# A change to a kernel

A Trainium2 kernel in Tile for eight cores. Each change is traced through the code before it is run; then its result is given, and at the end why.

## The inputs

From the reference program:

~~~python
D_MODEL = 2048
BATCH = 1
SEQ = 256
DEPTH = 2
W_CONV = D_MODEL // 2
HEAD_DIM = 64
N_Q_HEADS = (D_MODEL // 2) // HEAD_DIM
N_KV_HEADS = N_Q_HEADS // 4
GQA_GROUP = N_Q_HEADS // N_KV_HEADS
W_ATT = N_Q_HEADS * HEAD_DIM
W_KV = N_KV_HEADS * HEAD_DIM
W_MIX = W_CONV + W_ATT
IN_SPLITS = [W_CONV, W_CONV, W_CONV, W_ATT, W_KV, W_KV, W_ATT]
W_IN = sum(IN_SPLITS)
CONV_WIDTH = 31
CONV_PAD = CONV_WIDTH // 2
WINDOW = 128
BLK = 128
NUM_BUCKETS = 32
MAX_DISTANCE = 128
PLE_DIM = 256
EPS = 1e-6
NEG = -1e30
kernel_name = "hybrid_conv_swa_parallel_encoder"
_drawn_inputs = setup_float32
def setup_float32(seed: int = 0) -> dict:
    key = jax.random.key(0)
    ks = jax.random.split(key, 16)
    f32 = jnp.float32
    nrm = lambda k, shp, s: (jax.random.normal(k, shp, f32) * s)
    return {
        "x": nrm(ks[0], (BATCH, SEQ, D_MODEL), 1.0),
        "p": nrm(ks[1], (DEPTH, BATCH, SEQ, PLE_DIM), 1.0),
        "norm_g": 1.0 + nrm(ks[2], (DEPTH, D_MODEL), 0.02),
        "w_in": nrm(ks[3], (DEPTH, D_MODEL, W_IN), D_MODEL ** -0.5),
        "conv_w": nrm(ks[4], (DEPTH, CONV_WIDTH, W_CONV), CONV_WIDTH ** -0.5),
        "conv_b": nrm(ks[5], (DEPTH, W_CONV), 0.02),
        "cln_g": 1.0 + nrm(ks[6], (DEPTH, W_CONV), 0.02),
        "cln_b": nrm(ks[7], (DEPTH, W_CONV), 0.02),
        "sink": nrm(ks[8], (DEPTH, N_Q_HEADS), 0.5),
        "rel_bias": nrm(ks[9], (NUM_BUCKETS, N_Q_HEADS), 0.5),
        "w_out": nrm(ks[10], (DEPTH, W_MIX, D_MODEL), W_MIX ** -0.5),
        "w_pe": nrm(ks[11], (DEPTH, PLE_DIM, D_MODEL), PLE_DIM ** -0.5),
        "pe_g": 1.0 + nrm(ks[12], (DEPTH, D_MODEL), 0.02),
        "w_pg": nrm(ks[13], (DEPTH, D_MODEL, D_MODEL), D_MODEL ** -0.5),
        "final_g": 1.0 + nrm(ks[14], (D_MODEL,), 0.02),
    }
def setup_float32(seed=0):
    import zlib
    import numpy as np
    out = dict(_drawn_inputs(seed))
    spreads = {}
    factors = {'norm_g': 6.237,
     'conv_b': 4.911,
     'cln_g': 8.0,
     'cln_b': 8.0,
     'sink': 8.0,
     'pe_g': 23.48,
     'final_g': 7.728}
    for name, (base, spread) in spreads.items():
        noise = np.random.default_rng([zlib.crc32(name.encode()), seed]).standard_normal(out[name].shape)
        drawn = base * np.exp(spread * noise) if base else spread * noise
        out[name] = __import__('jax').numpy.asarray(drawn.astype(out[name].dtype))
    for name, factor in factors.items():
        out[name] = (out[name] * factor).astype(out[name].dtype)
    return out
def setup_inputs():
    return {k: jnp.asarray(v).astype(jnp.bfloat16) for k, v in setup_float32(0).items()}
~~~

## The kernel

This version passes the check below. Parts that the changes do not touch are left out, as marked.

~~~python
import numpy as np
import concourse.bass as bass
from concourse import mybir
from concourse.replica_groups import get_hbm_peer
BF = mybir.dt.bfloat16
F32 = mybir.dt.float32
FH = mybir.dt.float16
ALU = mybir.AluOpType
ACT = mybir.ActivationFunctionType
AX = mybir.AxisListType
ENG = mybir.EngineType
EPS = 1e-6
TAPS = (25, 24)
NEG = -1e30
SEG_OFF = {"val": 0, "glu": 1024, "z": 2048, "q": 3072, "k": 4096, "v": 4352, "bz": 4608}
SLOT = {"glu": 0, "val": 256, "q": 512, "bz": 768, "z": 1024, "k": 1280, "v": 1344}
def input_shard_spec():
    return {}
def _bucket_table():
    rel = np.arange(512) - 255
    half, max_exact = 16, 8
    ret = (rel > 0).astype(np.int32) * half
    n = np.abs(rel)
    large = max_exact + (np.log(np.maximum(n, 1) / max_exact) / np.log(128 / max_exact)
                         * (half - max_exact)).astype(np.int32)
# ... lines 26 to 32 left out
def kernel(tc, ins, outs):
    with tc.manual_schedule(engines={ENG.PE, ENG.DVE, ENG.Activation, ENG.SP, ENG.Pool}):
        _kernel(tc, ins, outs)
def _kernel(tc, ins, outs):
    nc = tc.nc
    sp = nc.sync
    V, A, P, T = nc.vector, nc.scalar, nc.gpsimd, nc.tensor
    out = outs[0]
    x, p = ins["x"], ins["p"]
    with tc.sbuf_pool(name="sb", bufs=1) as sb, tc.psum_pool(name="ps", bufs=8) as pp, \
            tc.tile_pool(name="dr", bufs=1, space=bass.MemoryType.DRAM) as dr:
        def ps(shape=(128, 512), dtype=F32):
            return pp.tile(list(shape), dtype, name="ps", tag="ps")
        def new(nm, shape, dt=F32, tag=None):
            return sb.tile(list(shape), dt, name=nm, tag=tag or nm)
        pt = new("pt", [128, 4, 256], BF)
        rng = new("rng", [16, 128], BF)
        A.dma_start(out=rng[:], in_=ins["norm_g"][0].rearrange("(k c) -> k c", c=128))
# ... lines 51 to 58 left out
        A.dma_start(out=xh[:, 1, :], in_=x[0, 128:256, bass.ds(aeven * 1024, 1024)])
        L2 = range(2)
        xr1 = [[new(f"xr1_{l}{i}", [128, 256], FH) for i in L2] for l in L2]
        xr2 = [new(f"xr2_{l}", [128, 2, 256], F32) for l in L2]
        xr3 = [new(f"xr3_{l}", [128, 256], FH) for l in L2]
        xr4 = [new(f"xr4_{l}", [128, 256], FH) for l in L2]
        mixA = [[new(f"mixA{l}{t}", [128, 8, 128], FH) for t in L2] for l in L2]
# ... lines 66 to 78 left out
        A.activation(out=warm[:], in_=wz[:, 0:1], func=ACT.Tanh)
# ... lines 80 to 84 left out
        V.tensor_copy(out=idb[:], in_=idf[:])
# ... lines 86 to 90 left out
        def load(out_, in_, depth=None):
            d = sp.dma_start(out=out_, in_=in_)
            if depth and len(chain) >= depth:
                tc.add_manual_dep(d.ins, chain[-depth].ins.name,
                                  mybir.DependencyInfo(mybir.DependencyClass.Sync, mybir.DependencyReason.DATA),
                                  reason="bound the loads queued ahead of an exchange")
            chain.append(d)
        win = [new(f"win{l}", [128, 8, 1408], BF, tag=f"win{l}") for l in L2]
        def load_win(l, seg, parts=1, depth=None, only=None):
            w = 64 if seg in "kv" else 256
            src = ins["w_in"][l].rearrange("(k p) c -> p k c", p=128)
            cs = bass.ds(pair * w + SEG_OFF[seg], w)
            n = 8 // parts
            for i in range(parts) if only is None else [only]:
                if l == 0:
                    s_ = src[:, bass.ds(par * 8 + i * n, n), cs]
                else:
                    s_ = ins["w_in"][l].rearrange("(r j p) c -> p r j c", p=128, j=2)[:, i * n:(i + 1) * n, bass.ds(par, 1), cs]
                    s_ = s_.rearrange("p r j c -> p (r j) c")
                load(win[l][:, i * n:(i + 1) * n, SLOT[seg]:SLOT[seg] + w], s_, depth)
# ... lines 111 to 139 left out
        V.tensor_copy(out=idh[:], in_=idf[:])
        idb2 = new("idb2", [128, 128], BF)
        V.tensor_scalar(out=idb2[:], in0=idf[:], scalar1=0.5, scalar2=None, op0=ALU.mult)
# ... lines 143 to 152 left out
        V.tensor_copy(out=selK[:, 64:128], in_=idb[:, 0:64])
        V.tensor_copy(out=selV[:], in_=idb[:, 64:128])
        with tc.collective(replica_groups=[list(range(8))], shared_outs=shared, sems=39) as cc:
            sems = list(cc.sems)
            def gather(dst, src, repeat="R p f -> S p R f", rearrange=None):
                s = sems.pop(0)
                inc = cc.remote_dma_broadcast_einops(dst[:], src, remote_sem=s, repeat=repeat if not rearrange else None,
                                                     rearrange=rearrange)
                cc.wait_inc(s, inc, acquire=[dst[:]])
            def swap(dst, src):
                s = sems.pop(0)
                for arm in tc.SwitchCoreId([ENG.Pool], n=128):
                    peer = get_hbm_peer(arm.pa)
                    cc.remote_dma(dst[:], src[:], remote_sem=s, pid=peer.peer_pid, routing_id=peer.peer_routing_id,
                                  dma_engine_mask=peer.peer_dma_mask)
                cc.wait_inc(s, 16, acquire=[dst[:]])
            def rsqrt_cols(nm, ssum, n, scale):
                tmp = new(nm + "_t", [128, n])
                V.tensor_scalar(out=tmp[:], in0=ssum, scalar1=scale, scalar2=EPS, op0=ALU.mult, op1=ALU.add)
                dst = new(nm, [128, n])
                P.tensor_tensor(out=dst[:], in0=tmp[:], in1=mhalf[:, 0:n], op=ALU.pow)
                return dst
            def rowcast(bc, src, ident):
                for i in range(src.shape[1]):
                    T.matmul(bc[:, 128 * i:128 * i + 128], lhsT=src[:, i:i + 1].broadcast_to([128, 128]), rhs=ident[:],
                             start=True, stop=True)
            def rowcast2(bc, nm, src):
                hi, lo = new(nm + "_hi", [128, 2], BF), new(nm + "_lo", [128, 2], BF)
                V.tensor_copy(out=hi[:], in_=src)
                V.tensor_tensor(out=lo[:], in0=src, in1=hi[:], op=ALU.subtract)
                for i in L2:
                    for term in (hi, lo):
                        T.matmul(bc[:, 128 * i:128 * i + 128], lhsT=term[:, i:i + 1].broadcast_to([128, 128]), rhs=idb2[:],
                                 start=term is hi, stop=term is lo)
            def fill(dst, n):
                for _ in range(n):
                    T.matmul(dst[:], lhsT=wz[:, 0:128], rhs=wz[:, 0:dst.shape[1]], start=True, stop=True)
# ... lines 190 to 195 left out
            def x_stat(t):
                junk = new(f"junk{t}", [128, 1024], BF, tag="junk")
                return A.activation(out=junk[:], in_=xh[:, t, :], func=ACT.Square, accum_out=xss[:, t:t + 1])
# ... lines 199 to 211 left out
            def load_ccw():
                tp = ps((128, 64), BF)
                T.transpose(tp[:, 0:62], rcw[:], idb[0:62, 0:62])
                V.tensor_copy(out=ccw[:], in_=tp[:, 0:62])
                V.tensor_copy(out=ccwf[:], in_=tp[:, 0:62])
            def build_diag(l):
                d = new(f"diag{l}", [128, 31, 128], BF, tag="diag")
                diag.append(d)
                if l == 1:
                    act_taps(1, 0, 15)
                    return
                for a, b in ((0, 8), (8, 16), (16, 24)):
                    diag_taps(0, a, b)
            def act_taps(l, a, b):
                for k in range(a, b):
                    A.activation(out=diag[l][:, k, :], in_=idb[:], func=ACT.Copy, scale=ccwf[:, 31 * l + k:31 * l + k + 1])
            def diag_taps(l, a, b):
                V.tensor_tensor(out=diag[l][:, a:b, :], in0=idb[:].unsqueeze(1).broadcast_to([128, b - a, 128]),
                                in1=ccw[:, 31 * l + a:31 * l + b].unsqueeze(2).broadcast_to([128, b - a, 128]), op=ALU.mult)
# ... lines 231 to 233 left out
            def load_cols():
                tp = ps((128, 128), BF)
                T.transpose(tp[:], rows[:], idb[:])
                V.tensor_copy(out=cols[:], in_=tp[:, 0:16])
# ... lines 238 to 242 left out
            def side_bias():
                for hh in L2:
                    tp = ps()
                    T.matmul(tp[:], lhsT=rb[:, hh:hh + 1].broadcast_to([33, 128]), rhs=bt[:], start=True, stop=True)
                    ts = new(f"ts{hh}", [128, 512], BF)
                    A.copy(out=ts[:], in_=tp[:])
                    td = dr.tile([128, 512], BF, name=f"td{hh}")
                    tds.append((td, ts))
            def side_store(g):
                gated(lambda: [load(td[:], ts[:]) for td, ts in tds], g)
            def side_read():
                for hh in L2:
                    tt = new(f"toep{hh}", [128, 384], BF)
                    d = tds[hh][0][:]
                    sp.dma_start(out=tt[:], in_=bass.AP(tensor=d.tensor, offset=d.offset + 127, ap=[[511, 128], [1, 384]]))
                    toep.append(tt)
            def load_e():
                load(pt[:], p.rearrange("l b (t p) c -> p (l b t) c", p=128))
                load(wpe[:], ins["w_pe"].rearrange("l (k p) c -> p (l k) c", p=128)[:, :, bass.ds(pid * 256, 256)])
            def load_wo(l_, ks):
                load_sq(wout[l_], ins["w_out"][l_], ks)
            def load_wg(l_, ks):
                load_sq(wpg[l_], ins["w_pg"][l_], ks)
            def load_xo():
                load(xo[:], x[0].rearrange("(t p) c -> p t c", p=128)[:, :, bass.ds(pid * 256, 256)])
            def load_tail():
                sp.dma_start(out=pegr[:], in_=ins["pe_g"][1:2, cs256].broadcast_to([128, 256]))
                sp.dma_start(out=fgr[:], in_=ins["final_g"][cs256].unsqueeze(0).broadcast_to([128, 256]))
            wout = [new("wo0", [128, 16, 256], BF)]
            wpg = [new("wg0", [128, 16, 256], BF)]
            def load_sq(dst, src, order, depth=3):
                for k in order:
                    load(dst[:, k:k + 4, :],
                         src.rearrange("(k p) c -> p k c", p=128)[:, k:k + 4, bass.ds(pid * 256, 256)], depth)
            def gated(fn, inst):
                n = len(chain)
                fn()
                tc.add_manual_dep(chain[n].ins, inst.ins.name,
                                  mybir.DependencyInfo(mybir.DependencyClass.Sync, mybir.DependencyReason.DATA),
                                  reason="keep the DMA queues free for exchanges")
# ... lines 283 to 287 left out
            def load_h():
                tp = ps((128, 512), BF)
                for j in L2:
                    for t in L2:
                        T.transpose(tp[:, 256 * j + 128 * t:256 * j + 128 * t + 128], xo[:, t, 128 * j:128 * j + 128], idb[:])
                A.copy(out=h[:].rearrange("p j c -> p (j c)"), in_=tp[:])
            def e_tr(tp, a, b):
                for i in range(a, b):
                    for t in L2:
                        T.transpose(tp[:, 256 * i + 128 * t:256 * i + 128 * t + 128],
                                    pt[:, 2 * (i // 2) + t, 128 * (i % 2):128 * (i % 2) + 128], idb[:])
# ... lines 299 to 310 left out
            def e_out(ep):
                v3 = [e_[:].rearrange("p (j c) -> p j c", j=2) for e_ in ep]
                A.activation(out=esq[:, 0:2, :], in_=v3[0], func=ACT.Square)
                for t in L2:
                    A.activation(out=esq[:, 2 + t, :], in_=ep[1][:, 256 * t:256 * t + 256], func=ACT.Square,
                                 accum_out=est[:, 2 + t:3 + t])
            def e_copy(ep):
                for i, e_ in enumerate(ep):
                    V.tensor_copy(out=eT[:, 2 * i:2 * i + 2, :], in_=e_[:].rearrange("p (j c) -> p j c", j=2))
            def e_stat(estp):
                for t in L2:
                    for j in L2:
                        T.matmul(estp[:, t:t + 1], lhsT=esq[:, j, 128 * t:128 * t + 128],
                                 rhs=onesb[:], start=j == 0, stop=j == 1)
            def e_send(estp):
                g = V.tensor_copy(out=est[:, 0:2], in_=estp)
                gated(lambda: load_win(1, "glu", 2, 3, 0), g)
                gather(est_all, est[:])
            def e_rstd(c):
                ess, est_ = new(f"ess{c}", [128, 2]), new(f"est_{c}", [128, 2])
                o = slice(2 * c, 2 * c + 2)
                V.tensor_reduce(out=ess[:], in_=est_all[:, :, o].rearrange("p r f -> p f r"), axis=AX.X, op=ALU.add)
                V.tensor_scalar(out=est_[:], in0=ess[:], scalar1=1.0 / 2048, scalar2=EPS, op0=ALU.mult, op1=ALU.add)
                P.tensor_tensor(out=re[:, o], in0=est_[:], in1=mhalf[:, 0:2], op=ALU.pow)
            pegh = new("pegh", [128, 256])
            def e_scale0(ebc):
                for j in L2:
                    V.scalar_tensor_tensor(out=eh[:, j, :], in0=eT[:, j, :], scalar=cols[:, 6 + j:7 + j],
                                           in1=ebc[:], op0=ALU.mult, op1=ALU.mult)
            def e_scale1():
                V.tensor_scalar(out=pegh[:], in0=pegr[:], scalar1=0.5, scalar2=None, op0=ALU.mult)
                for t in L2:
                    V.scalar_tensor_tensor(out=eh[:, 2 + t, :], in0=eT[:, 2 + t, :], scalar=re[:, 2 + t:3 + t],
                                           in1=pegh[:], op0=ALU.mult, op1=ALU.mult)
            rx = None
            for l in L2:
                def rhs(k, t):
                    if l == 0:
                        return hT[:, k, :]
                    return he[t][:, k, :]
                TS = [None] if l == 0 else [0, 1]
                def part(acc, base, o, t):
                    dst = acc[:, base:base + 256] if t is None else acc[:, base + 128 * t:base + 128 * t + 128]
                    for k in range(8):
                        T.matmul(dst, lhsT=win[l][:, k, o:o + 128], rhs=rhs(k, t), start=k == 0, stop=k == 7)
                def pair_part(acc, s):
                    for t in TS:
                        for c in L2:
                            part(acc, 256 * c, SLOT[s] + 128 * c, t)
                def own(acc):
                    return acc[:, bass.ds(vpar * 256, 256)]
                def theirs(acc):
                    return acc[:, bass.ds(apar, 256)]
                def tile_(nm, dt=F32, w=256, tag=None):
                    return new(nm + str(l), [128, w], dt, tag=tag or nm)
                def msum(nm, acc, recv):
                    s_ = tile_(nm + "m")
                    V.tensor_tensor(out=s_[:], in0=acc, in1=recv, op=ALU.add)
                    return s_
                def mscale(nm, s_, dt=F32, scale=None):
                    o = tile_(nm, dt)
                    if scale is None:
                        V.tensor_tensor(out=o[:], in0=s_[:], in1=rh[:], op=ALU.mult)
                    else:
                        V.scalar_tensor_tensor(out=o[:], in0=s_[:], scalar=scale, in1=rh[:], op0=ALU.mult, op1=ALU.mult)
                    return o
# ... lines 377 to 380 left out
                def half_rstd():
                    rbc = ps((128, 256))
                    rowcast2(rbc, f"rx{l}", rx[:, 0:2])
                    A.copy(out=rh[:], in_=rbc[:])
                if l == 0:
# ... lines 386 to 397 left out
                    xs2 = new("xs2", [128, 2])
                    V.tensor_tensor(out=xs2[:], in0=xss[:], in1=xsr[:], op=ALU.add)
                    rx = rsqrt_cols("rx", xs2[:], 2, 1.0 / 2048)
                    g = A.copy(out=st1[1][:], in_=theirs(vl))
                    swap(xr1[l][1], st1[1])
                    side_store(g)
                    load_win(0, "z", 2)
                    side_read()
                    kv, qq_ = ps((128, 256)), ps()
                    part(kv, 0, SLOT["k"], None)
                    half_rstd()
                    A.copy(out=st2[:, 0, :], in_=kv[:])
                    for k in range(8):
                        for c in L2:
                            T.matmul(qq_[:, 256 * c:256 * c + 256], lhsT=win[0][:, k, SLOT["q"] + 128 * c:SLOT["q"] + 128 * c + 128],
                                     rhs=hT[:, k, :], start=k + c == 0, stop=k + c == 8)
                else:
                    for acc, s in ((gl, "glu"), (vl, "val")):
                        for c in L2:
                            part(acc, 256 * c, SLOT[s] + 128 * c, 0)
                        if acc is gl:
                            stat1(1)
                    kv, qq_ = ps((128, 256)), ps()
                    part(kv, 0, SLOT["k"], 0)
                    diag_taps(1, 23, 31)
                    hss = new("hss", [128, 2])
                    V.tensor_reduce(out=hss[:], in_=hst[:].rearrange("p r f -> p f r"), axis=AX.X, op=ALU.add)
                    rx = rsqrt_cols("rx1", hss[:], 2, 1.0 / 2048)
                    for c in L2:
                        part(gl, 256 * c, SLOT["glu"] + 128 * c, 1)
                    A.copy(out=st1[0][:], in_=theirs(gl))
                    swap(xr1[l][0], st1[0])
                    for c in L2:
                        part(vl, 256 * c, SLOT["val"] + 128 * c, 1)
                    g = A.copy(out=st1[1][:], in_=theirs(vl))
                    swap(xr1[l][1], st1[1])
                    w1 = new("w1", [128, 32, 256], BF, tag="win0")
                    wout.append(w1[:, 0:16, :])
                    wpg.append(w1[:, 16:32, :])
                    gated(lambda: load_wo(1, (0, 4)), g)
                    part(kv, 0, SLOT["k"], 1)
                    A.copy(out=st2[:, 0, :], in_=kv[:])
                    half_rstd()
                    for t in L2:
                        for c in L2:
                            part(qq_, 256 * c, SLOT["q"] + 128 * c, t)
                ghm = msum("gh", own(gl), xr1[l][0][:])
                if l == 0:
                    diag_taps(0, 24, 27)
                gh = mscale("gh", ghm)
                vhm = msum("vh", own(vl), xr1[l][1][:])
                gt = tile_("gt")
                A.activation(out=gt[:], in_=gh[:], func=ACT.Tanh)
                gate_w1 = A.copy(out=st2[:, 1, :], in_=theirs(qq_))
                swap(xr2[l], st2)
                vh = mscale("vh", vhm)
                V.scalar_tensor_tensor(out=apad[:, 15:271], in0=gt[:], scalar=1.0, in1=vh[:], op0=ALU.add, op1=ALU.mult)
                if l == 1:
                    gated(lambda: (load_win(1, "bz", 2, 3), load_wo(1, (8, 12)), load_wg(1, (0,))), gate_w1)
                else:
                    gated(lambda: (load_e(), load_win(0, "bz", 2, 3), load_wo(0, (0,)), load_xo()), gate_w1)
                    load_cols()
                    V.tensor_scalar(out=halfg[:], in0=cols[:, 2:6], scalar1=0.5, scalar2=None, op0=ALU.mult)
                    V.tensor_copy(out=sinkf[:], in_=sink[:])
                cb = cols[:, l:l + 1]
                cps = [ps((128, 128)), ps((128, 128))]
                zl = ps()
                if l == 1:
                    for c in L2:
                        part(zl, 256 * c, SLOT["z"] + 128 * c, 0)
                def conv(t, a, b):
                    for k in range(a, b):
                        T.matmul(cps[t][:], lhsT=diag[l][:, k, :],
                                 rhs=apad[:, k + 128 * t:k + 128 * t + 128], start=k == 0, stop=k == 30 and t == 0)
                acc, acc16 = tile_("acc", F32, 128), tile_("acc16", FH, 128)
                def taps(a, b):
                    for k in range(a, b):
                        src, w = apad[:, k + 128:k + 256], ccwf[:, 31 * l + k:31 * l + k + 1]
                        if k == TAPS[l]:
                            V.tensor_scalar(out=acc[:], in0=src, scalar1=w, scalar2=None, op0=ALU.mult)
                        else:
                            V.scalar_tensor_tensor(out=(acc16 if k == 30 else acc)[:], in0=src, scalar=w, in1=acc[:],
                                                   op0=ALU.mult, op1=ALU.add)
                y16, ysq = tile_("y16", FH), tile_("ysq", BF)
                lp = ps((128, 16))
                def y_stats(t):
                    o = slice(128 * t, 128 * t + 128)
                    A.activation(out=y16[:, o], in_=cps[t][:], func=ACT.Identity, bias=cb)
                    A.activation(out=ysq[:, o], in_=cps[t][:], func=ACT.Square, bias=cb)
                def y_mm(t):
                    o = slice(128 * t, 128 * t + 128)
                    T.matmul(lp[:, t:t + 1], lhsT=y16[:, o], rhs=onesk[:], start=True, stop=True)
                    T.matmul(lp[:, 2 + t:3 + t], lhsT=ysq[:, o], rhs=onesk[:], start=True, stop=True)
                conv(0, 0, 31)
                y_stats(0)
                conv(1, 0, 12)
                taps(TAPS[l], TAPS[l] + 4)
                kvbm = msum("kvb", kv[:], xr2[l][:, 0, :])
                qbm = msum("qb", own(qq_), xr2[l][:, 1, :])
                kvb = mscale("kvb", kvbm, FH, 2.0)
                qb_ = mscale("qb", qbm, FH, 0.25)
                taps(TAPS[l] + 4, 31)
                kp, vp = ps((128, 256)), ps((128, 128))
                T.matmul(kp[:], lhsT=selK[:], rhs=kvb[:], start=True, stop=True)
                for kb in L2:
                    T.matmul(vp[:, 64 * kb:64 * kb + 64], lhsT=kvb[:, 128 * kb:128 * kb + 128], rhs=selV[:],
                             start=True, stop=True)
                kz, vz = tile_("kz", FH), tile_("vz", FH, 128)
                A.copy(out=kz[:], in_=kp[:])
                A.copy(out=vz[:], in_=vp[:])
                if l == 1:
# ... lines 509 to 514 left out
                def scores(hh):
                    for qq in L2:
                        o = sc[hh][:, 256 * qq:256 * qq + 256]
                        T.matmul(o, lhsT=qb_[64 * hh:64 * hh + 64, 128 * qq:128 * qq + 128],
                                 rhs=(kz if hh else kvb)[64 * hh:64 * hh + 64, :], start=True, stop=True)
                e = new(f"e{l}", [128, 4, 256], FH, tag="e")
                den, nm, es = tile_("den", F32, 4), tile_("nm", F32, 4), tile_("es", F32, 4)
                mx, ns = tile_("mx", F32, 4), tile_("ns", F32, 4)
                sb_ = new(f"sb{l}", [128, 4, 256], F32, tag="scb")
                def rowmax(hh):
                    for qq in L2:
                        i = 2 * hh + qq
                        V.tensor_tensor_reduce(out=sb_[:, i, :], in0=sc[hh][:, 256 * qq:256 * qq + 256],
                                               in1=toep[hh][:, 128 * (1 - qq):128 * (1 - qq) + 256], scale=1.0,
                                               scalar=sinkf[:, 2 * l + hh:2 * l + hh + 1], op0=ALU.add, op1=ALU.max,
                                               accum_out=mx[:, i:i + 1])
                    V.tensor_scalar(out=nm[:, 2 * hh:2 * hh + 2], in0=mx[:, 2 * hh:2 * hh + 2], scalar1=-1.0, scalar2=None,
                                    op0=ALU.mult)
                    V.tensor_scalar(out=ns[:, 2 * hh:2 * hh + 2], in0=mx[:, 2 * hh:2 * hh + 2], scalar1=-1.0,
                                    scalar2=sinkf[:, 2 * l + hh:2 * l + hh + 1], op0=ALU.mult, op1=ALU.add)
                def exps(hh):
                    for qq in L2:
                        i = 2 * hh + qq
                        A.activation(out=e[:, i, :], in_=sb_[:, i, :], func=ACT.Exp,
                                     bias=nm[:, i:i + 1], accum_out=den[:, i:i + 1])
                    if hh:
                        A.activation(out=es[:], in_=ns[:], func=ACT.Exp)
                def send_half(nm_, acc, dst):
                    st = tile_(nm_, FH)
                    g = A.copy(out=st[:], in_=theirs(acc))
                    swap(dst, st)
                    return g
                def silu_b(nm_, hh_, th_):
                    o = tile_(nm_ + "s")
                    V.scalar_tensor_tensor(out=o[:], in0=th_[:], scalar=1.0, in1=hh_[:], op0=ALU.add, op1=ALU.mult)
                    return o
                scores(0)
                if l == 0:
                    ptp = ps((128, 1024), BF)
                    e_tr(ptp, 0, 2)
                y_mm(1)
                lst = tile_("lst", F32, 4)
                gate_lst = V.tensor_copy(out=lst[:], in_=lp[:, 0:4])
                gather(lst_all[l], lst[:])
                rowmax(0)
                if l == 0:
                    gated(lambda: load_wo(0, (4, 8, 12)), gate_lst)
                    e_tr(ptp, 2, 4)
                    A.copy(out=pT[:].rearrange("p i c -> p (i c)"), in_=ptp[:])
                    scores(1)
                    pair_part(zl, "z")
                    exps(0)
                else:
                    for c in L2:
                        part(zl, 256 * c, SLOT["z"] + 128 * c, 1)
                    gated(lambda: load_wg(1, (4, 8)), send_half("st3", zl, xr3[l]))
                    scores(1)
                    exps(0)
                ls, rm = tile_("ls", F32, 4), tile_("rm", FH, 4)
                m2, var, var2 = tile_("m2", F32, 2), tile_("var", F32, 2), tile_("var2", F32, 2)
                V.tensor_reduce(out=ls[:], in_=lst_all[l][:].rearrange("p r f -> p f r"), axis=AX.X, op=ALU.add)
                V.tensor_tensor(out=m2[:], in0=ls[:, 0:2], in1=ls[:, 0:2], op=ALU.mult)
                V.tensor_tensor(out=var[:], in0=ls[:, 2:4], in1=m2[:], op=ALU.subtract)
                V.tensor_scalar(out=var2[:], in0=var[:], scalar1=0.0, scalar2=EPS, op0=ALU.max, op1=ALU.add)
                P.tensor_tensor(out=rm[:, 0:2], in0=var2[:], in1=mhalf[:, 0:2], op=ALU.pow)
                if l == 0:
                    gated(lambda: load_wg(0, (0, 4)), send_half("st3", zl, xr3[l]))
                rowmax(1)
                exps(1)
                V.tensor_tensor(out=rm[:, 2:4], in0=ls[:, 0:2], in1=rm[:, 0:2], op=ALU.mult)
                bl, lbc = ps(), ps()
                bzp = [(c, t) for t in TS for c in L2]
                nb = len(bzp) // 2
                for c, t in bzp[:nb]:
                    part(bl, 256 * c, SLOT["bz"] + 128 * c, t)
                rowcast(lbc, rm, idh)
                for c, t in bzp[nb:]:
                    part(bl, 256 * c, SLOT["bz"] + 128 * c, t)
                t1, t2, th, uh = tile_("t1", tag="ghm"), tile_("t2", tag="vhm"), tile_("lnt", tag="gt"), tile_("uh", tag="gh")
                uz, ya, yb = tile_("uz", tag="vh"), tile_("ya", FH), tile_("yb", FH)
                def ln_a(t, step):
                    o, o2 = slice(128 * t, 128 * t + 128), slice(256 + 128 * t, 384 + 128 * t)
                    if step == 0:
                        V.tensor_tensor(out=t1[:, o], in0=y16[:, o], in1=lbc[:, o], op=ALU.mult)
                    else:
                        V.tensor_tensor(out=t2[:, o], in0=t1[:, o], in1=lbc[:, o2], op=ALU.subtract)
                def ln_act(t):
                    o = slice(128 * t, 128 * t + 128)
                    A.activation(out=th[:, o], in_=t2[:, o], func=ACT.Tanh, scale=halfg[:, l:l + 1], bias=halfg[:, 2 + l:3 + l])
                    if t == 0:
                        A.activation(out=uh[:, o], in_=t2[:, o], func=ACT.Identity, scale=halfg[:, l:l + 1],
                                     bias=halfg[:, 2 + l:3 + l])
                def ln_b(t, step):
                    o = slice(128 * t, 128 * t + 128)
                    if step == 0:
                        V.tensor_tensor(out=uz[:, o], in0=uh[:, o], in1=zs[:, o], op=ALU.mult)
                    else:
                        V.scalar_tensor_tensor(out=ya[:, o], in0=th[:, o], scalar=1.0, in1=uz[:, o], op0=ALU.add, op1=ALU.mult)
                        gather(mixA[l][t], ya[:, o])
                prT = new(f"prT{l}", [128, 2, 512], FH, tag="prT")
                tpe = ps((128, 1024), FH)
                for kb in L2:
                    for i in range(4):
                        T.transpose(tpe[:, 512 * kb + 128 * i:512 * kb + 128 * i + 128], e[:, i, 128 * kb:128 * kb + 128], idh[:])
                zhm = msum("zh", own(zl), xr3[l][:])
                ln_a(0, 0)
                zh = mscale("zh", zhm)
                zt = tile_("zt")
                A.activation(out=zt[:], in_=zh[:], func=ACT.Tanh)
                ln_a(1, 0)
                ln_a(0, 1)
                dt_, rc4 = tile_("dt", F32, 4), tile_("rc4", FH, 4)
                V.tensor_tensor(out=dt_[:], in0=den[:], in1=es[:], op=ALU.add)
                ln_a(1, 1)
                with nc.allow_low_precision(reason="operand of an fp16 product"):
                    V.reciprocal(out=rc4[:], in_=dt_[:])
                g4 = send_half("st4", bl, xr4[l])
                gated(lambda: load_wg(1, (12,)) if l else load_wg(0, (8, 12)), g4)
                ln_act(0)
                zs = silu_b("z", zh, zt)
                V.tensor_copy(out=prT[:, 0, :], in_=tpe[:, 0:512])
                A.copy(out=prT[:, 1, :], in_=tpe[:, 512:1024])
                V.tensor_scalar(out=uh[:, 128:256], in0=t2[:, 128:256], scalar1=halfg[:, l:l + 1],
                                scalar2=halfg[:, 2 + l:3 + l], op0=ALU.mult, op1=ALU.add)
                bhm = msum("bh", own(bl), xr4[l][:])
                ln_b(0, 0)
                bh = mscale("bh", bhm)
                ln_act(1)
                bth = tile_("bt")
                A.activation(out=bth[:], in_=bh[:], func=ACT.Tanh)
                ln_b(0, 1)
                pv, recb = ps((128, 256)), ps((128, 256))
                for hh in L2:
                    for qq in L2:
                        i = 2 * hh + qq
                        T.matmul(recb[64 * hh:64 * hh + 64, 128 * qq:128 * qq + 128],
                                 lhsT=rc4[:, i:i + 1].broadcast_to([128, 64]), rhs=idh[:], start=True, stop=True)
                if l == 0:
                    ep = e_mm()
                else:
                    fill(pv, 4)
                for hh in L2:
                    for kb in L2:
                        T.matmul(pv[64 * hh:64 * hh + 64, :], lhsT=vz[:, 64 * kb:64 * kb + 64],
                                 rhs=prT[:, kb, 256 * hh:256 * hh + 256], start=kb == 0, stop=kb == 1)
                bhr = tile_("bhr", tag="bhm")
                V.tensor_tensor(out=bhr[:], in0=bh[:], in1=recb[:], op=ALU.mult)
                ln_b(1, 0)
                bs = silu_b("b", bhr, bth)
                ln_b(1, 1)
                for t in L2:
                    o = slice(128 * t, 128 * t + 128)
                    gy = V.tensor_tensor(out=yb[:, o], in0=pv[:, o], in1=bs[:, o], op=ALU.mult)
                    gather(mixB[l][t], yb[:, o])
                if l == 0:
                    e_out(ep)
                    load_h()
                    build_diag(1)
                wo = [[ps((128, 128)) for j in L2] for t in L2]
                hm16 = [[new(f"hm16{l}{t}{j}", [128, 128], FH, tag=f"hm16{t}{j}") for j in L2] for t in L2]
                hme = [new(f"hme{l}{t}", [128, 2, 128], F32, tag=f"hme{t}") for t in L2]
                if l == 1:
                    fill(wo[0][0], 18)
                for t in L2:
# ... lines 679 to 683 left out
                    for j in L2:
                        for k in range(8):
                            T.matmul(wo[t][j][:], lhsT=wout[l][:, k, 128 * j:128 * j + 128],
                                     rhs=mixA[l][t][:, k, :], start=k == 0, stop=False)
                for t in L2:
                    o = slice(128 * t, 128 * t + 128)
                    for j in L2:
                        for k in range(8):
                            T.matmul(wo[t][j][:], lhsT=wout[l][:, 8 + k, 128 * j:128 * j + 128],
                                     rhs=mixB[l][t][:, k, :], start=False, stop=k == 7)
                        last = V.tensor_tensor(out=hm16[t][j][:], in0=wo[t][j][:], in1=h[:, j, o], op=ALU.add)
                        gather(hma[l][t][j], hm16[t][j][:])
                        if l == 0 and (t, j) == (0, 0):
                            e_rstd(0)
                if l == 0:
                    gated(lambda: (load_win(1, "glu", 2, 3, 1), load_win(1, "val", 2, 3), load_tail()), last)
                    for t in L2:
                        for j in L2:
                            V.tensor_tensor(out=hme[t][:, j, :], in0=wo[t][j][:],
                                            in1=h[:, j, 128 * t:128 * t + 128], op=ALU.add)
                    e_rstd(1)
                sqs = [new(f"sq{l}{t}", [128, 2, 128], BF, tag=f"sq{t}") for t in L2]
                stp = ps((128, 2))
                def stat_mm(t):
                    for j in L2:
                        T.matmul(stp[:, t:t + 1], lhsT=sqs[t][:, j, :], rhs=onesb[:], start=j == 0, stop=j == 1)
                def stat1(t):
                    stat_mm(t)
                    if t == 1:
                        hs = new("hs", [128, 2])
                        V.tensor_copy(out=hs[:], in_=stp[:])
                        gather(hst, hs[:])
                def gate(t, done):
                    o = slice(128 * t, 128 * t + 128)
                    wgs = [ps((128, 128)), ps((128, 128))]
                    th = new(f"gth{l}{t}", [128, 2, 128], F32, tag=f"gth0{t}")
                    ge = new(f"ge{l}{t}", [128, 2, 128], F32, tag=f"ge0{t}")
                    for j in L2:
                        for r in range(8):
                            T.matmul(wgs[j][:], lhsT=wpg[l][:, 2 * r, 128 * j:128 * j + 128], rhs=hma[l][t][0][:, r, :],
                                     start=r == 0, stop=False)
                    if t == 0:
                        ebc = ps((128, 256))
                        rowcast2(ebc, "re", re[:, 0:2])
                        e_scale0(ebc)
                    for j in L2:
                        for r in range(8):
                            T.matmul(wgs[j][:], lhsT=wpg[l][:, 2 * r + 1, 128 * j:128 * j + 128], rhs=hma[l][t][1][:, r, :],
                                     start=False, stop=r == 7)
                        A.activation(out=th[:, j, :], in_=wgs[j][:], func=ACT.Tanh, scale=0.5)
                    def mul_e(j):
                        V.scalar_tensor_tensor(out=ge[:, j, :], in0=th[:, j, :], scalar=1.0, in1=eh[:, j, o], op0=ALU.add,
                                               op1=ALU.mult)
                    def add_h(j):
                        V.tensor_tensor(out=h[:, j, o], in0=ge[:, j, :], in1=hme[t][:, j, :], op=ALU.add)
                    mul_e(0)
                    add_h(0)
                    mul_e(1)
                    done(t, 0)
                    add_h(1)
                    done(t, 1)
                    A.activation(out=sqs[t][:], in_=h[:, :, o], func=ACT.Square)
                if l == 0:
                    pays = [new(f"pay{t}", [128, 4, 2, 128], FH) for t in L2]
                    def payload(t, j):
                        src = h[:, j:j + 1, 128 * t:128 * t + 128].broadcast_to([128, 4, 128])
                        if j == 0:
                            A.activation(out=pays[t][:, :, j, :], in_=src, func=ACT.Copy, scale=cols[:, 10:11])
                        else:
                            g = V.tensor_scalar(out=pays[t][:, :, j, :], in0=src, scalar1=cols[:, 11:12], scalar2=None,
                                                op0=ALU.mult)
                        if j == 1:
                            gather(he[t], pays[t][:].rearrange("p a j c -> p (a j) c"), rearrange="R p S f -> S p R f")
                            if t == 0:
                                gated(lambda: (load_win(1, "k", 1, 3), load_win(1, "v", 1, 3)), g)
                            else:
                                gated(lambda: (load_win(1, "q", 2, 3), load_win(1, "z", 2, 3)), g)
                    gate(0, payload)
                    gate(1, payload)
                    stat1(0)
                    diag_taps(1, 15, 23)
                    continue
                ots = [new(f"ot{t}", [128, 2048], BF, tag="xg" if t else "xh") for t in L2]
                ht = [new(f"ht{t}", [128, 256]) for t in L2]
                ge = [new(f"get{t}", [128, 256], F32, tag=f"ge0{t}") for t in L2]
                gth = [new(f"gtht{t}", [128, 256], F32, tag=f"gth0{t}") for t in L2]
                fbs = [new(f"fb{t}", [128, 256], FH) for t in L2]
                fs = [new(f"fs{t}", [128, 2]) for t in L2]
                rfs = []
                def residual():
                    for t in L2:
                        tp = ps((128, 256), FH)
                        for j in L2:
                            T.transpose(tp[:, 128 * j:128 * j + 128], hm16[t][j][:], idh[:])
                        V.tensor_tensor(out=hme[t][:].rearrange("p j c -> p (j c)"), in0=tp[:], in1=eh[:, 2 + t, :], op=ALU.add)
                def finish_r(t):
                    fss, tmp, rf = new(f"fss{t}", [128, 1]), new(f"rft{t}", [128, 1]), new(f"rf{t}", [128, 1])
                    V.tensor_reduce(out=fss[:], in_=fst[t][:].rearrange("p r f -> p (r f)"), axis=AX.X, op=ALU.add)
                    yield
                    V.tensor_scalar(out=tmp[:], in0=fss[:], scalar1=1.0 / 2048, scalar2=EPS, op0=ALU.mult, op1=ALU.add)
                    P.tensor_tensor(out=rf[:], in0=tmp[:], in1=mhalf[:, 0:1], op=ALU.pow)
                    rfs.append(rf)
                    yield
                def finish_o(t, a, c):
                    o = slice(1024 * a, 1024 * a + 1024)
                    dst = ots[t][:, o].rearrange("p (r j f) -> p r j f", r=4, j=2)[:, :, c, :]
                    src = fin[t][c][:, 4 * a:4 * a + 4, :]
                    if a and (t == 0 or c == 0):
                        A.activation(out=dst, in_=src, func=ACT.Copy, scale=rfs[t][:, 0:1])
                    else:
                        V.tensor_scalar(out=dst, in0=src, scalar1=rfs[t][:, 0:1], scalar2=None, op0=ALU.mult)
                    if c:
                        (A if a else sp).dma_start(out=out[0, 128 * t:128 * t + 128, o], in_=ots[t][:, o])
                def finish(t):
                    for a, c in ((0, 0), (1, 0), (0, 1), (1, 1)):
                        finish_o(t, a, c)
                def gate_mm(t, jin, wgs, c):
                    for r in range(8):
                        T.matmul(wgs[c][:], lhsT=hma[l][t][jin][:, r, :], rhs=wpg[l][:, 2 * r + jin, 128 * c:128 * c + 128],
                                 start=r + jin == 0, stop=r + jin == 8)
# ... lines 804 to 812 left out
                    def mul_e(o):
                        V.tensor_tensor(out=ge[t][:, o], in0=gth[t][:, o], in1=eh[:, 2 + t, o], op=ALU.mult)
                    def add_h(c, o):
                        V.tensor_tensor(out=ht[t][:, o], in0=ge[t][:, o], in1=hme[t][:, c, :], op=ALU.add)
                    def scale_g(o):
                        V.tensor_tensor(out=fbs[t][:, o], in0=ht[t][:, o], in1=fgr[:, o], op=ALU.mult)
# ... lines 819 to 840 left out
~~~

## The check

Each version is built for the chip and then run in the instruction-level simulator with its race detector on. The run must end, and the outputs must be finite and agree with the reference within bounds. A version can fail by a data race, a semaphore race, a deadlock, NaN or inf, wrong values, a read of memory that it has not written, or a refusal by the build. The simulator fills memory that was never written with NaN and refuses most reads of bytes that still belong to an earlier tile. Tile gives a tile its slot at its first write; tiles of one tag take their slots in the order in which the code first writes them, while other ready work may be reordered; a deadlock over slots is found when the kernel is built.

## Change 1, to the kernel above

~~~diff
--- before.py
+++ after.py
@@ -10,7 +10,7 @@
 AX = mybir.AxisListType
 ENG = mybir.EngineType
 EPS = 1e-6
-TAPS = (25, 24)
+TAPS = (24, 22)
 NEG = -1e30
 SEG_OFF = {"val": 0, "glu": 1024, "z": 2048, "q": 3072, "k": 4096, "v": 4352, "bz": 4608}
 SLOT = {"glu": 0, "val": 256, "q": 512, "bz": 768, "z": 1024, "k": 1280, "v": 1344}
@@ -324,7 +324,7 @@
                                  rhs=onesb[:], start=j == 0, stop=j == 1)
             def e_send(estp):
                 g = V.tensor_copy(out=est[:, 0:2], in_=estp)
-                gated(lambda: load_win(1, "glu", 2, 3, 0), g)
+                gated(lambda: load_wg(0, (12,)), g)
                 gather(est_all, est[:])
             def e_rstd(c):
                 ess, est_ = new(f"ess{c}", [128, 2]), new(f"est_{c}", [128, 2])
@@ -434,7 +434,7 @@
                     w1 = new("w1", [128, 32, 256], BF, tag="win0")
                     wout.append(w1[:, 0:16, :])
                     wpg.append(w1[:, 16:32, :])
-                    gated(lambda: load_wo(1, (0, 4)), g)
+                    gated(lambda: (load_win(1, "z", 2, 3, 1), load_wo(1, (0,))), g)
                     part(kv, 0, SLOT["k"], 1)
                     A.copy(out=st2[:, 0, :], in_=kv[:])
                     half_rstd()
@@ -453,18 +453,15 @@
                 vh = mscale("vh", vhm)
                 V.scalar_tensor_tensor(out=apad[:, 15:271], in0=gt[:], scalar=1.0, in1=vh[:], op0=ALU.add, op1=ALU.mult)
                 if l == 1:
-                    gated(lambda: (load_win(1, "bz", 2, 3), load_wo(1, (8, 12)), load_wg(1, (0,))), gate_w1)
+                    gated(lambda: (load_win(1, "bz", 2, 3), load_wo(1, (4, 8, 12))), gate_w1)
                 else:
-                    gated(lambda: (load_e(), load_win(0, "bz", 2, 3), load_wo(0, (0,)), load_xo()), gate_w1)
+                    gated(lambda: (load_e(), load_win(0, "bz", 2, 3)), gate_w1)
                     load_cols()
                     V.tensor_scalar(out=halfg[:], in0=cols[:, 2:6], scalar1=0.5, scalar2=None, op0=ALU.mult)
                     V.tensor_copy(out=sinkf[:], in_=sink[:])
                 cb = cols[:, l:l + 1]
                 cps = [ps((128, 128)), ps((128, 128))]
                 zl = ps()
-                if l == 1:
-                    for c in L2:
-                        part(zl, 256 * c, SLOT["z"] + 128 * c, 0)
                 def conv(t, a, b):
                     for k in range(a, b):
                         T.matmul(cps[t][:], lhsT=diag[l][:, k, :],
@@ -558,15 +555,14 @@
                 gather(lst_all[l], lst[:])
                 rowmax(0)
                 if l == 0:
-                    gated(lambda: load_wo(0, (4, 8, 12)), gate_lst)
+                    gated(lambda: load_wo(0, (0, 4, 8)), gate_lst)
                     e_tr(ptp, 2, 4)
                     A.copy(out=pT[:].rearrange("p i c -> p (i c)"), in_=ptp[:])
                     scores(1)
                     pair_part(zl, "z")
                     exps(0)
                 else:
-                    for c in L2:
-                        part(zl, 256 * c, SLOT["z"] + 128 * c, 1)
+                    pair_part(zl, "z")
                     gated(lambda: load_wg(1, (4, 8)), send_half("st3", zl, xr3[l]))
                     scores(1)
                     exps(0)
@@ -578,71 +574,49 @@
                 V.tensor_scalar(out=var2[:], in0=var[:], scalar1=0.0, scalar2=EPS, op0=ALU.max, op1=ALU.add)
                 P.tensor_tensor(out=rm[:, 0:2], in0=var2[:], in1=mhalf[:, 0:2], op=ALU.pow)
                 if l == 0:
-                    gated(lambda: load_wg(0, (0, 4)), send_half("st3", zl, xr3[l]))
+                    gated(lambda: (load_wo(0, (12,)), load_xo(), load_wg(0, (0,))), send_half("st3", zl, xr3[l]))
                 rowmax(1)
                 exps(1)
                 V.tensor_tensor(out=rm[:, 2:4], in0=ls[:, 0:2], in1=rm[:, 0:2], op=ALU.mult)
                 bl, lbc = ps(), ps()
                 bzp = [(c, t) for t in TS for c in L2]
-                nb = len(bzp) // 2
-                for c, t in bzp[:nb]:
-                    part(bl, 256 * c, SLOT["bz"] + 128 * c, t)
                 rowcast(lbc, rm, idh)
-                for c, t in bzp[nb:]:
+                for c, t in bzp:
                     part(bl, 256 * c, SLOT["bz"] + 128 * c, t)
                 t1, t2, th, uh = tile_("t1", tag="ghm"), tile_("t2", tag="vhm"), tile_("lnt", tag="gt"), tile_("uh", tag="gh")
                 uz, ya, yb = tile_("uz", tag="vh"), tile_("ya", FH), tile_("yb", FH)
-                def ln_a(t, step):
-                    o, o2 = slice(128 * t, 128 * t + 128), slice(256 + 128 * t, 384 + 128 * t)
-                    if step == 0:
-                        V.tensor_tensor(out=t1[:, o], in0=y16[:, o], in1=lbc[:, o], op=ALU.mult)
-                    else:
-                        V.tensor_tensor(out=t2[:, o], in0=t1[:, o], in1=lbc[:, o2], op=ALU.subtract)
-                def ln_act(t):
-                    o = slice(128 * t, 128 * t + 128)
-                    A.activation(out=th[:, o], in_=t2[:, o], func=ACT.Tanh, scale=halfg[:, l:l + 1], bias=halfg[:, 2 + l:3 + l])
-                    if t == 0:
-                        A.activation(out=uh[:, o], in_=t2[:, o], func=ACT.Identity, scale=halfg[:, l:l + 1],
-                                     bias=halfg[:, 2 + l:3 + l])
-                def ln_b(t, step):
-                    o = slice(128 * t, 128 * t + 128)
-                    if step == 0:
-                        V.tensor_tensor(out=uz[:, o], in0=uh[:, o], in1=zs[:, o], op=ALU.mult)
-                    else:
-                        V.scalar_tensor_tensor(out=ya[:, o], in0=th[:, o], scalar=1.0, in1=uz[:, o], op0=ALU.add, op1=ALU.mult)
-                        gather(mixA[l][t], ya[:, o])
+                hg, hb = halfg[:, l:l + 1], halfg[:, 2 + l:3 + l]
+                V.tensor_tensor(out=t1[:], in0=y16[:], in1=lbc[:, 0:256], op=ALU.mult)
+                V.tensor_tensor(out=t2[:], in0=t1[:], in1=lbc[:, 256:512], op=ALU.subtract)
+                A.activation(out=th[:], in_=t2[:], func=ACT.Tanh, scale=hg, bias=hb)
+                V.tensor_scalar(out=uh[:], in0=t2[:], scalar1=hg, scalar2=hb, op0=ALU.mult, op1=ALU.add)
                 prT = new(f"prT{l}", [128, 2, 512], FH, tag="prT")
                 tpe = ps((128, 1024), FH)
                 for kb in L2:
                     for i in range(4):
                         T.transpose(tpe[:, 512 * kb + 128 * i:512 * kb + 128 * i + 128], e[:, i, 128 * kb:128 * kb + 128], idh[:])
                 zhm = msum("zh", own(zl), xr3[l][:])
-                ln_a(0, 0)
+                dt_, rc4 = tile_("dt", F32, 4), tile_("rc4", FH, 4)
                 zh = mscale("zh", zhm)
                 zt = tile_("zt")
                 A.activation(out=zt[:], in_=zh[:], func=ACT.Tanh)
-                ln_a(1, 0)
-                ln_a(0, 1)
-                dt_, rc4 = tile_("dt", F32, 4), tile_("rc4", FH, 4)
                 V.tensor_tensor(out=dt_[:], in0=den[:], in1=es[:], op=ALU.add)
-                ln_a(1, 1)
+                g4 = send_half("st4", bl, xr4[l])
+                gated(lambda: load_wg(1, (12,)) if l else load_wg(0, (4, 8)), g4)
                 with nc.allow_low_precision(reason="operand of an fp16 product"):
                     V.reciprocal(out=rc4[:], in_=dt_[:])
-                g4 = send_half("st4", bl, xr4[l])
-                gated(lambda: load_wg(1, (12,)) if l else load_wg(0, (8, 12)), g4)
-                ln_act(0)
                 zs = silu_b("z", zh, zt)
-                V.tensor_copy(out=prT[:, 0, :], in_=tpe[:, 0:512])
-                A.copy(out=prT[:, 1, :], in_=tpe[:, 512:1024])
-                V.tensor_scalar(out=uh[:, 128:256], in0=t2[:, 128:256], scalar1=halfg[:, l:l + 1],
-                                scalar2=halfg[:, 2 + l:3 + l], op0=ALU.mult, op1=ALU.add)
+                V.tensor_tensor(out=uz[:], in0=uh[:], in1=zs[:], op=ALU.mult)
+                for t in L2:
+                    o = slice(128 * t, 128 * t + 128)
+                    V.scalar_tensor_tensor(out=ya[:, o], in0=th[:, o], scalar=1.0, in1=uz[:, o], op0=ALU.add, op1=ALU.mult)
+                    gather(mixA[l][t], ya[:, o])
+                for kb in L2:
+                    A.copy(out=prT[:, kb, :], in_=tpe[:, 512 * kb:512 * kb + 512])
                 bhm = msum("bh", own(bl), xr4[l][:])
-                ln_b(0, 0)
                 bh = mscale("bh", bhm)
-                ln_act(1)
                 bth = tile_("bt")
                 A.activation(out=bth[:], in_=bh[:], func=ACT.Tanh)
-                ln_b(0, 1)
                 pv, recb = ps((128, 256)), ps((128, 256))
                 for hh in L2:
                     for qq in L2:
@@ -659,9 +633,7 @@
                                  rhs=prT[:, kb, 256 * hh:256 * hh + 256], start=kb == 0, stop=kb == 1)
                 bhr = tile_("bhr", tag="bhm")
                 V.tensor_tensor(out=bhr[:], in0=bh[:], in1=recb[:], op=ALU.mult)
-                ln_b(1, 0)
                 bs = silu_b("b", bhr, bth)
-                ln_b(1, 1)
                 for t in L2:
                     o = slice(128 * t, 128 * t + 128)
                     gy = V.tensor_tensor(out=yb[:, o], in0=pv[:, o], in1=bs[:, o], op=ALU.mult)
@@ -696,7 +668,7 @@
                         if l == 0 and (t, j) == (0, 0):
                             e_rstd(0)
                 if l == 0:
-                    gated(lambda: (load_win(1, "glu", 2, 3, 1), load_win(1, "val", 2, 3), load_tail()), last)
+                    gated(lambda: (load_win(1, "glu", 2, 3), load_win(1, "val", 2, 3), load_tail()), last)
                     for t in L2:
                         for j in L2:
                             V.tensor_tensor(out=hme[t][:, j, :], in0=wo[t][j][:],
@@ -757,7 +729,7 @@
                             if t == 0:
                                 gated(lambda: (load_win(1, "k", 1, 3), load_win(1, "v", 1, 3)), g)
                             else:
-                                gated(lambda: (load_win(1, "q", 2, 3), load_win(1, "z", 2, 3)), g)
+                                gated(lambda: (load_win(1, "q", 2, 3), load_win(1, "z", 2, 3, 0)), g)
                     gate(0, payload)
                     gate(1, payload)
                     stat1(0)
~~~

### Trace

1. Hunks, in the diff's order.
- `TAPS = (24, 22)`: the split of conv half 1 between PE and DVE; `acc`, `acc16`, `cps[1]`.
- `e_send`: gates `load_wg(0, (12,))` in place of half 0 of win1 "glu".
- Layer 1, after `st1[1]`: win1 "z" half 1 plus `load_wo(1, (0,))` in place of `load_wo(1, (0, 4))`. Touches `w1`, tag "win0".
- `gate_w1`: layer 1 has bz and `load_wo(1, (4, 8, 12))`; layer 0 has e and bz only. The early `part(zl, ..., 0)` is removed.
- `gate_lst`: `load_wo(0, (0, 4, 8))`; layer 1 computes z with `pair_part`.
- st3, layer 0: wo0 group 12, xo, wg0 group 0.
- LayerNorm: half-tile helpers become whole-tile code; `lbc` is written before `bl`; wg0 groups (4, 8) are gated on g4.
- `last`: both halves of win1 "glu". Payload: win1 "z" half 0.

2. Taps. `taps(TAPS[l], TAPS[l] + 4)` then `taps(TAPS[l] + 4, 31)`. For l=0: k = 24, 25, 26, 27, then 28, 29, 30. For l=1: 22..25, then 26..30. The first k satisfies `k == TAPS[l]`, so `tensor_scalar` writes `acc` before any accumulation reads it; k=30 reads `acc` and writes `acc16`. `ccwf[:, 31*l + k]` for l=1, k=22 is column 53 of 62. The source `apad[:, k+128:k+256]` at k=22 is 150..277, inside what `conv` already reads. The PE end of the split, after `conv(1, 0, 12)`, is in left-out lines. Nothing printed disagrees with the new split.

3. win1 "z". `load_win(1, "z", 2, 3, 0)`: n = 4, i = 0, which writes k = 0..3 of columns 1024..1279. The later call with `only` = 1 writes k = 4..7. The first reader is now `pair_part(zl, "z")`, whose `part` loops k = 0..7 for t = 0, 1. The half-1 load is traced before the `ghm` section and the read after `lst`; both halves precede the read, so Tile has a writer to order against. In `gated`, the manual dependency lands on `chain[n]`, now the z load, and the wo load follows it on SP. This closes clean.

4. win1 "glu". The removed half 0 at `e_send` returns through `load_win(1, "glu", 2, 3)` under `last`, with `parts` = 2 and `only` = None, so i = 0 and 1. The reader is `part(gl, ...)` in layer 1, later. Complete.

5. wo0. Groups 0, 4, 8 come under `gate_lst` and 12 under st3. The reader, `wout[l][:, k]` with k = 0..15, comes at the output product, after both. wg0: group 0 at st3, 4 and 8 at g4, 12 in `e_send`. The sum is 0, 4, 8, 12. `load_xo` at st3 precedes `load_h`, which follows the yb loop. The call site of `e_send` is left out; its `est` gather must precede `e_rstd(0)`, which precedes `gate`. No gap is visible for layer 0.

6. wo1. `w1` is `[128, 32, 256]` BF, 16384 B per partition, in tag "win0" (22528 B, one slot). `wout.append(w1[:, 0:16, :])`, `wpg.append(w1[:, 16:32, :])`. Groups written: `load_wo(1, (0,))`, then `load_wo(1, (4, 8, 12))`. `load_sq` writes `dst[:, k:k + 4, :]`, so planes 0..3, then 4..15: complete.

7. wg1: which loads remain? Old: `load_wg(1, (0,))` under `gate_w1`, `load_wg(1, (4, 8))` at layer 1's st3, `load_wg(1, (12,))` at g4. New: the `gate_w1` tuple reads `(load_win(1, "bz", 2, 3), load_wo(1, (4, 8, 12)))`, with no wg term. The st3 line is unchanged context, `load_wg(1, (4, 8))`; g4 still has `load_wg(1, (12,)) if l`. The hunk after `st1[1]` adds only z and wo.

8. Could group 0 of wg1 arrive elsewhere? The diff's other wg calls all carry l_ = 0: `load_wg(0, (12,))`, `load_wg(0, (0,))`, and `load_wg(0, (4, 8))`, which the conditional gives only when l is 0. None targets `wpg[1]`. No printed line therefore writes `w1[:, 16:20, :]`. The left-out lines are unchanged; the passing version loaded this group in the printed line now altered.

9. Is that region read? `gate_mm` in layer 1 runs r = 0..7 with `rhs=wpg[l][:, 2 * r + jin, 128 * c:128 * c + 128]`. For r = 0, jin = 0 the plane is 0; for r = 0, jin = 1 plane 1; r = 1 gives planes 2 and 3; r = 2 gives planes 4 and 5, which are loaded; r = 7 gives 14 and 15. Planes 0..3 of `wpg[1]` are planes 16..19 of `w1`, bytes 8192..10239 of its row. That row lies in the slot of `win0`, whose last contents are layer 0's input weights. The product reads bytes that `w1` never wrote and that an earlier tile filled. The simulator's stated rule refuses such a read.

10. PSUM order. `zl` in layer 1 now takes its slot later, after `scores(0)`. By then `gl` and `vl` have their last readers in `msum` and `theirs`, and `kv` and `qq_` in `kvbm` and `qbm`, all traced earlier. `rowcast(lbc, rm, idh)` now precedes every `bl` product and holds PE until `rm[:, 2:4]`. That needs `ls`, the Pool `pow` and the DVE stream through `rowmax(1)`; `scores(1)` is already ahead on PE. None of these waits for `bl`, so no cycle appears. Each `lbc` column block is a single `start=True, stop=True` product, and each `part` group on `bl` finishes before the next starts; the Trainium skill's PSUM page says the first-matmul flag clears bits, not data, so finished columns survive.

11. LayerNorm rewrite. `t1` reads `y16` and `lbc[:, 0:256]`, one PSUM input on DVE. `t2` reads `t1` and `lbc[:, 256:512]`, where `rowcast` put rm columns 2 and 3. `uh` takes both pointer scalars from `halfg`, as its old second half did. `zs` is written by `silu_b` before `uz`; `uz` and `th` are written before `ya`. Tags "ghm", "vhm", "gt", "gh" and "vh" have last readers up to the `apad` write, before these tiles. Values are the same whole or halved. `prT[:, kb, :]` is copied for kb = 0, 1, both halves before the pv product. No printed line still calls `ln_a`, `ln_act` or `ln_b`.

12. Weighing. The missing `load_wg(1, (0,))` is met on every schedule when the layer 1 gate product reaches planes 0..3. No hang, race or refusal appears earlier in the printed lines. Stale weights used silently would give wrong values, but the stated check on bytes of an earlier tile stops the run first. The forecast is a failure by a read of memory not written under `w1`.

Verdict before the run: it reads memory that it has not written, or goes out of bounds (chance of passing: 3 in 100).

### Result

The version read memory that it had not written, or went out of bounds.

~~~text
concourse.bass_interp.WorkerFailure: Worker process crashed during simulation: 2 (exit code 1), 3 (exit code 1), 4 (exit code 1), 5 (exit code 1), 6 (exit code 1), 7 (exit code 1), 8 (exit code 1)
Worker 2 raised RuntimeError: Attempt to read data for sbuf tensor w1_2090 (id: 183) accessed memory that's potentially conflicting with
- win0_176 (line 47, id: 52)
(The other workers' errors are in this exception's `raised`, and on stderr.)
~~~

## Trying a fix

Steps 7 to 9 found it: `w1` in the message is the tile whose planes 16..19, `wpg[1]` planes 0..3, have no load, and `win0` is the earlier owner of tag "win0". The repair supplies group 0 at the layer 1 st3 gate, where groups 4 and 8 already load.

~~~diff
--- before.py
+++ after.py
@@ -564,5 +564,5 @@
                 else:
                     pair_part(zl, "z")
-                    gated(lambda: load_wg(1, (4, 8)), send_half("st3", zl, xr3[l]))
+                    gated(lambda: load_wg(1, (0, 4, 8)), send_half("st3", zl, xr3[l]))
                     scores(1)
                     exps(0)
~~~

Groups 0, 4 and 8 at st3 and 12 at g4 cover all sixteen planes before `gate_mm` reads them. No new tile, slot or exchange semaphore is added; one more load joins the SP chain, and its manual dependency names the same st3 copy. The remaining risk is a fault in left-out lines, such as the PE end of the tap split, which the first error may have hidden. It weighs little. Chance of passing: 90 in 100.

The patched version passed the check.

The run confirms that filling group 0 ends the refusal and that the outputs agree; the patched version was not run on a chip. The patch cures the fault and keeps every hunk of the change; in the st3 batch of layer 1, group 0 now loads ahead of 4 and 8. The `gate_w1` tuple, where the call stood before, is another place to mend. Apart from the patched line, no hunk was tested alone, so none is proven by itself.

## Why change 1 failed

The deciding rule is the simulator's, stated under the check: most reads of bytes that still belong to an earlier tile are refused, and this one was. Before the change, `load_wg(1, (0,))` in the `gate_w1` lambda protected the product; the change dropped it, and no printed line loads that group elsewhere. That the reader is `gate_mm` is likely, since its call is not printed. By the code, a chip would multiply by stale layer 0 input weights and give wrong values; not run.

The trace in hindsight. Steps 7 to 9 decided it, and they hold: they listed the remaining `load_wg` calls of layer 1, found group 0 missing and placed the gap in the old `win0` slot.

Step 9 takes the layer 1 use of `gate_mm` as given, although its call lies in left-out lines; steps 2 and 5 rest on left-out lines for the PE end of the conv split and the place of `e_send`.

The patched version differs from the failing one only by the added load, so its pass settles the doubts closed in steps 2 to 6, 10 and 11 as far as the simulator goes. The trace named no second fault, and none showed.

To carry over. When a change redistributes chunked weight loads among several gates, list for each layer and each weight the chunk indices that remain and check that they cover every plane the product reads, above all where the destination shares a tag with an earlier tile.
